# A change to a kernel

A Trainium2 kernel in raw Bass. Each change is traced through the code before it is run; then its result is given, and at the end why.

## The inputs

From the reference program:

~~~python
D_MODEL = 1024
BATCH = 1
SEQ = 512
DEPTH = 2
GRID_W = 64
CTX_LEN = 256
N_MIXERS = 2
D_FF = 4 * D_MODEL
N_MOD = 6
NORM_EPS = 1e-6
MLA_HEADS = 8
MLA_NOPE = 128
MLA_ROPE = 64
MLA_V = 128
MLA_Q_RANK = 384
MLA_KV_RANK = 256
ROPE_BASE = 10000.0
Q_BLOCK = 128
GLA_HEADS = 4
GLA_DK = D_MODEL // 2 // GLA_HEADS
GLA_DV = D_MODEL // GLA_HEADS
GLA_GATE_RANK = 16
GLA_TAU = 16.0
GLA_CHUNK = 64
N_MIXERS_2 = 4
DN_ALPHA = (2.0 * DEPTH) ** 0.25
DN_BETA = (8.0 * DEPTH) ** -0.25
LN_EPS = 1e-5
GDN_HEADS = 8
GDN_DK = D_MODEL // GDN_HEADS
GDN_DV = D_MODEL // GDN_HEADS
GDN_CONV = 4
GDN_CHUNK = 64
RET_HEADS = 4
RET_DK = D_MODEL // RET_HEADS
RET_DV = 2 * D_MODEL // RET_HEADS
RET_CHUNK = 128
RET_ROPE_BASE = 10000.0
GMLP_CHUNK = 128
GMLP_WIDTH = 2 * D_MODEL
GMLP_GROUPS = 8
SB_HEADS = 16
SB_DH = D_MODEL // SB_HEADS
SB_BLOCK = 128
FFN_HIDDEN = ((8 * D_MODEL // 3 + 255) // 256) * 256
FFN_CONV = 3
F32 = jnp.float32
_drawn_inputs = setup_inputs
def setup_inputs(seed=0):
    out = dict(first_inputs(seed))
    for name, value in second_inputs(seed + 1).items():
        if name != "x":
            out[name + "_2"] = value
    return out
def setup_inputs(seed=0):
    import zlib
    import numpy as np
    out = dict(_drawn_inputs(seed))
    spreads = {}
    factors = {'mla_g_q': 8.0,
     'mla_g_kv': 5.35,
     'gla_b_gate': 3.069,
     'gla_g_o': 51.139,
     'cond_b_2': 34.928,
     'ada_b_2': 4.539,
     'ffn_conv_b_2': 8.0,
     'gdn_norm_w_2': 21.352}
    for name, (base, spread) in spreads.items():
        noise = np.random.default_rng([zlib.crc32(name.encode()), seed]).standard_normal(out[name].shape)
        drawn = base * np.exp(spread * noise) if base else spread * noise
        out[name] = jnp.asarray(drawn.astype(out[name].dtype))
    for name, factor in factors.items():
        out[name] = (out[name] * factor).astype(out[name].dtype)
    return out
~~~

## The kernel

This version passes the check below. Parts that the changes do not touch are left out, as marked.

~~~python
import numpy as np
import concourse.bass as bass
from concourse import mybir
from contextlib import ExitStack
ACT = mybir.ActivationFunctionType
ALU = mybir.AluOpType
F32 = mybir.dt.float32
U32 = mybir.dt.uint32
XY = mybir.AxisListType.XY
P = 128
D = 1024
DB = D // P
CTX, SEQ = 256, 512
T = CTX + SEQ
HALF = T // 2
# ... lines 16 to 19 left out
MLA_H, NOPE, ROPE, Q_RANK, KV_RANK = 8, 128, 64, 384, 256
GLA_H, GLA_DV, GATE_RANK = 4, 256, 16
# ... lines 22 to 25 left out
LT = SEQ // P
# ... lines 27 to 29 left out
for _name, _n in [
    ("ada_b", 96), ("c", 8), ("c_ctx", 8), ("c_2", 8), ("cond_b", 8),
    ("ada_b_2", 96), ("ln_g_2", 32),
    ("norm_g", 64), ("ln_b_2", 32), ("mla_g_q", 3), ("mla_g_kv", 2), ("gla_b_gate", 8), ("gla_g_o", 2),
# ... lines 34 to 38 left out
    VEC[_name] = (_rows // P, _rows % P, _n)
    _rows += _n
VEC_TILES = _rows // P
STAGES = [
# ... lines 43 to 49 stand in the diff
    ("ret_head", 4, 4, 12), ("ret_out", 1, 4, 8),
    ("ffn1_up", 11, 2, 2), ("ffn1_down", 4, 2, 2),
]
GROUP0, UNIT0, GROUPS, UNITS = {}, {}, {}, {}
_g = _u = 0
for _s, _n, _gi, _ui in STAGES:
    GROUP0[_s], UNIT0[_s], GROUPS[_s], UNITS[_s] = _g, _u, _gi, _ui
# ... lines 57 to 62 left out
MOD_AT = 512 - 96
# ... lines 64 to 72 left out
class Steps:
    def __init__(self, eng, sem):
        self.eng, self.sem, self.n, self.it, self.per, self.local = eng, sem, 0, None, 0, 0
    def did(self, ins):
        ins.then_inc(self.sem, 1)
        if self.it is None:
            self.n += 1
        else:
            self.local += 1
    def settle(self):
        v = self.n if self.it is None else self.it * self.per + (self.n + self.local)
        self.eng.wait_ge(self.sem, v)
    def enter(self, it, per):
        self.it, self.per, self.local = it, per, 0
    def leave(self, iterations):
        assert self.local == self.per, (self.local, self.per)
        self.n, self.it = self.n + iterations * self.per, None
def first_and_second_block(nc, A, out):
    ctx = ExitStack()
    with ctx:
        def sb(name, shape, dt=F32):
            return ctx.enter_context(nc.sbuf_tensor(name, shape, dt))
        def sem(name):
            return ctx.enter_context(nc.semaphore(name))
        xT = sb("xT", [P, DB, T])
        hT = sb("hT", [P, DB, T])
        arena = sb("arena", [P, FFB * T])
        wring = [sb(f"wring{s}", [P, 4096]) for s in range(2)]
        base_tab = sb("base_tab", [P, 2 * P])
        ident, ones = base_tab[:, 0:P], base_tab[:, P:2 * P]
# ... lines 103 to 107 left out
        eps = sb("eps", [P, 2])
        sq = sb("sq", [P, 2, T])
        rstd = sb("rstd", [P, T])
        gate1 = sb("gate1", [P, DB, 2, GATE_RANK])
        gate2 = sb("gate2", [GATE_RANK, 2, P])
# ... lines 113 to 117 left out
        sc = ctx.enter_context(nc.psum_tensor("sc", [P, 2, 2, 512], F32))
        at = [0]
        def carve(*shape):
            n = int(np.prod(shape))
            a = arena[:, at[0]:at[0] + n]
            at[0] += n
            assert at[0] <= FFB * T, at[0]
            if len(shape) == 1:
                return a
            names = " ".join(f"a{i}" for i in range(len(shape)))
            return a.rearrange(f"p ({names}) -> p {names}", **{f"a{i}": s for i, s in enumerate(shape)})
# ... lines 129 to 131 left out
        o_tok = carve(LT, D)
        at[0] = 0
        hid = carve(FFB, T)
        relu = sq
# ... lines 136 to 154 left out
        small = carve(2, 4)
        at[0] = 0
        hgate = carve(2, T)
        g_q = carve(SEQ)
# ... lines 159 to 167 stand in the diff
        g_et = carve(2, 12)
        g_dec = carve(2, QT)
        g_qt = carve(2, SEQ)
        g_kt = carve(2, SEQ)
        g_ke = carve(2, T)
        g_qS = carve(2, SEQ)
        g_kE = carve(2, T)
        g_kEt = carve(2, 5 * P)
        g_AT = carve(2, SEQ)
        g_S = carve(2, 5, GLA_DV)
# ... lines 178 to 209 left out
        r_s = carve(LT, SEQ)
        r_o = carve(4, SEQ)
        r_out = carve(16, SEQ)
        mod_w = [a.rearrange("p (k n) -> p k n", k=MOD_K)
                 for a in (tab[:, 0:512], tab[:, 512:1024], tab[:, 1024:1536], rstd[:, 0:512])]
        mod_acc = tab[:, 1536:2048].rearrange("p (s v n) -> p s v n", s=2, v=2)
        mod_psum = sc[:, 1, 1, :]
        rot2, dup, rotdup = tab[:, 0:P], tab[0:64, P:2 * P], tab[0:64, 2 * P:3 * P]
        rcos, rsin = tab[:, 384:384 + SEQ], tab[:, 896:896 + SEQ]
        keep64, tri_fb = tab[:, 0:T], tab[:, T:T + 2 * P]
# ... lines 220 to 225 left out
        gate2_in = sem("gate2_in")
# ... lines 227 to 229 left out
        acc_ready = sem("acc_ready")
# ... lines 231 to 243 left out
        n_mean, n_cent = sem("n_mean"), sem("n_cent")
        lat_ready, krope_ready = sem("lat_ready"), sem("krope_ready")
        qrope_ready, s_ready = sem("qrope_ready"), sem("s_ready")
        p_max, p_exp, p_ready = sem("p_max"), sem("p_exp"), sem("p_ready")
# ... lines 248 to 253 stand in the diff
        d_sq, d_std, d_norm, d_diff = sem("d_sq"), sem("d_std"), sem("d_norm"), sem("d_diff")
        d_exp, d_lt, d_lm, d_qe = sem("d_exp"), sem("d_lt"), sem("d_lm"), sem("d_qe")
        d_init, d_rr, d_done, d_glr = sem("d_init"), sem("d_rr"), sem("d_done"), sem("d_glr")
        f_conv, f_silu = sem("f_conv"), sem("f_silu")
        r_rotd, r_cent, r_sq, r_done = sem("r_rotd"), sem("r_cent"), sem("r_sq"), sem("r_done")
        o_turned, o_moved = sem("o_turned"), sem("o_moved")
        def unit(stage, j):
            return acc[:, (UNIT0[stage] + j) % 2]
        def flat(a):
            return a.rearrange("p a n -> p (a n)")
        def halves(a):
            return a.rearrange("p (h n) -> p h n", h=2)
# ... lines 266 to 271 left out
        def finished(eng, stage, it, j):
            eng.wait_ge(acc_ready, UNIT0[stage] + j + 1 + it * UNITS[stage])
        def emptied(eng, stage, it, j):
            u = UNIT0[stage] + j
            eng.wait_ge(acc_free[u % 2], u // 2 + 1 + it * (UNITS[stage] // 2))
        def claim(eng, stage, it, j):
            u = UNIT0[stage] + j
            if u >= 2:
                eng.wait_ge(acc_free[u % 2], u // 2 + it * (UNITS[stage] // 2))
        def free(ins, stage, j):
            ins.then_inc(acc_free[(UNIT0[stage] + j) % 2], 1)
# ... lines 283 to 288 left out
        def dyncol(name, i):
            t, r, _ = VEC[name]
            return cols[:, t, bass.ds(i + r, 1)]
        def mod_slot(i, q):
            return (MOD_Q * i + q) % MOD_SLOTS
        def piece(phase, it, i, by=1):
# ... lines 295 to 312 left out
        def _(sp):
            def slot_free(stage, it, j):
                g = GROUP0[stage] + j
                if g >= 2:
                    sp.wait_ge(w_used, g + it * GROUPS[stage])
                return g % 2
            def load(stage, it, j, src, k, n):
                s = slot_free(stage, it, j)
                dst = wring[s][:, 0:k * n].rearrange("p (k n) -> p k n", k=k)
                sp.dma_start(dst, src).then_inc(w_loaded[s], 16)
# ... lines 323 to 327 left out
            def in_columns(stage, w, n, k):
# ... lines 329 to 333 left out
                with sp.Fori(0, its) as it:
                    for j in range(2):
                        load(stage, it, j, wv[:, :, bass.ds(it * (2 * n) + j * n, n)], k, n)
            def down(stage, w, k, phase=None):
                wv = blocks(w)
                if phase is not None:
                    sp.wait_ge(n_mul, (16, 32, 40)[phase])
                with sp.Fori(0, 4) as it:
                    for j in range(2):
# ... lines 343 to 345 left out
                        for i in range(j * MOD_UNIT, (j + 1) * MOD_UNIT):
                            for q in range(MOD_Q):
                                s = mod_slot(i, q)
                                sp.wait_ge(mod_used[s], piece(phase, it, i))
                                sp.dma_start(mod_w[s], aw[phase + 1][:, MOD_K * q:MOD_K * (q + 1), bass.ds(
# ... lines 351 to 355 left out
            with sp.Fori(0, MLA_H // 2) as it:
# ... lines 357 to 361 left out
                    load("mla_pair", it, 4 + j, cw[:, :, bass.ds(it * 256 + j * P, P)], DB, P)
            in_columns("mla_out", A["mla_w_o"][0], 512, DB)
            in_columns("mlp0_up", A["mlp_w1"][0], 512, DB)
            down("mlp0_down", A["mlp_w2"][0], FFB, 0)
# ... lines 366 to 372 stand in the diff
                load("gla_head", it, 2, gv[:, :, bass.ds(it * GLA_DV, GLA_DV)], DB, GLA_DV)
                load("gla_head", it, 3, gr[:, :, bass.ds(it * GLA_DV, GLA_DV)], DB, GLA_DV)
            in_columns("gla_out", A["gla_w_o"][0], 512, DB)
            in_columns("mlp1_up", A["mlp_w1"][1], 512, DB)
            sp.wait_ge(g_done, GLA_H + 1)
            down("mlp1_down", A["mlp_w2"][1], FFB, 1)
            gi = blocks(A["gdn_w_in_2"])
            with sp.Fori(0, GDN_H // 2) as it:
# ... lines 381 to 383 left out
            def ffn(i):
                up = blocks(A["ffn_up_2"][i])
                with sp.Fori(0, HIDB // 2) as it:
                    for j in range(2):
                        load(f"ffn{i}_up", it, j, up[:, :, bass.ds(it * 256 + j * HID, 256)], DB, 256)
                if i == 0:
                    sp.wait_ge(d_done, GDN_H // 2 + 1)
# ... lines 391 to 393 left out
            with sp.Fori(0, RET_H) as it:
# ... lines 395 to 402 left out
            for t in range(LT):
                sp.wait_ge(o_moved, t + 1)
                sp.dma_start(out[0, t * P:(t + 1) * P, :], o_tok[:, t, :]).then_inc(out_done, 16)
            sp.wait_ge(out_done, 16 * LT)
        @block.tensor
        def _(pe):
            def group(stage, it, j, k, n):
                s = loaded(pe, stage, it, j)
                begun[0] = True
                return wring[s][:, 0:k * n].rearrange("p (k n) -> p k n", k=k)
            begun = [False]
            def mm(o, lhsT, rhs, start, stop):
                ins = pe.matmul(o, lhsT, rhs, start=start, stop=stop)
                if begun[0]:
                    ins.then_inc(w_used, 1)
                    begun[0] = False
                return ins
            def linear(u, w, m, x, n, nk, rows=P, at=0):
                for k in range(nk):
                    if n == T:
                        for h in range(2):
                            last = mm(u[at:at + rows, h, 0:HALF], w[:, k, m:m + rows],
                                      x(k)[:, h * HALF:(h + 1) * HALF], k == 0, k == nk - 1)
                    else:
                        last = mm(u[at:at + rows, 0, 0:n], w[:, k, m:m + rows], x(k), k == 0, k == nk - 1)
                return last
# ... lines 429 to 445 left out
            seq_h = lambda k: hT[:, k, CTX:T]
            all_h = lambda k: hT[:, k, :]
# ... lines 448 to 518 left out
            with pe.Fori(0, MLA_H // 2) as it:
                wq = group(S, it, 0, 3, 384)
                for j, m in ((0, 0), (1, 192)):
                    claim(pe, S, it, j)
                    linear(unit(S, j), wq, m, lambda k: cq[:, k, :], T, 3).then_inc(acc_ready, 1)
                claim(pe, S, it, 2)
                linear(unit(S, 2), wq, 128, lambda k: cq[:, k, :], T, 3, rows=64)
                linear(unit(S, 2), wq, 320, lambda k: cq[:, k, :], T, 3, rows=64, at=64).then_inc(acc_ready, 1)
                wkv = group(S, it, 1, 2, 512)
                for j, m in ((3, 0), (4, 256)):
                    claim(pe, S, it, j)
                    linear(unit(S, j), wkv, m, lambda k: ckv[:, k, :], T, 2).then_inc(acc_ready, 1)
# ... lines 531 to 581 left out
            def out_proj(stage, x, n, nk, per):
                for j in range(8):
                    if j % per == 0:
                        w = group(stage, 0, j // per, nk, per * P)
                    claim(pe, stage, 0, j)
                    linear(unit(stage, j), w, (j % per) * P, x, n, nk).then_inc(acc_ready, 1)
            emptied(pe, "mla_pair", 3, 33)
            out_proj("mla_out", lambda k: attn[:, k, :], T, DB, 4)
            def mlp(i, n, x, h):
                up = f"mlp{i}_up"
                with pe.Fori(0, 4) as it:
                    for j in range(8):
                        if j % 4 == 0:
                            w = group(up, it, j // 4, DB, 512)
                        claim(pe, up, it, j)
                        linear(unit(up, j), w, (j % 4) * P, x, n, DB).then_inc(acc_ready, 1)
# ... lines 598 to 605 left out
            mlp(0, T, all_h, lambda k: hid[:, k, :])
# ... lines 607 to 610 left out
            for d in range(2):
                claim(pe, "gla_gate", 0, d)
                linear(unit("gla_gate", d), gate1[:, :, d, :], 0, all_h, T, DB,
                       rows=GATE_RANK).then_inc(acc_ready, 1)
# ... lines 615 to 658 stand in the diff
                        u = unit(S, 10 + 2 * d + i // 4)
                        last = pe.matmul(u[:, (i % 4) // 2, (i % 2) * 256:(i % 2) * 256 + 256],
# ... lines 661 to 681 stand in the diff
                        pe.matmul(o, g_v[:, 2 + t, v], g_AT[:, 1, tok], start=False, stop=False)
# ... lines 683 to 693 stand in the diff
            square_sum("h1m", SEQ)
            pe.wait_ge(h_ready, 32)
            mlp(1, SEQ, seq_h, lambda k: hid[:, k, 0:SEQ])
            square_sum("y1m", SEQ)
            pe.wait_ge(h_ready, 40)
            pe.wait_ge(ab_in, 48)
            for j in range(2):
                claim(pe, "gdn_gate", 0, j)
                linear(unit("gdn_gate", j), w_ab, 8 * j, seq_h, SEQ, DB, rows=GDN_H).then_inc(acc_ready, 1)
            pe.wait_ge(tab_in, 48)
            pe.wait_ge(d_rows, 2)
            for r in range(2):
                for c in range(LT):
                    last = pe.transpose(sc[:, 1, 0, (r * LT + c) * 8:(r * LT + c) * 8 + 8],
# ... lines 708 to 710 left out
            pe.matmul(sc[:, 1, 1, 0:32], last_row, d_col[:, 1].rearrange("p c h -> p (c h)"), start=True,
                      stop=True).then_inc(d_cols, 1)
            S = "gdn_pair"
            tiles = [(e, c) for e in range(2) for c in range(LT)]
            with pe.Fori(0, GDN_H // 2) as it:
                for j in range(3):
                    w = group(S, it, j, DB, 256)
                    claim(pe, S, it, j)
                    for e in range(2):
                        for k in range(DB):
                            last = mm(unit(S, j)[:, e, :], w[:, k, e * P:(e + 1) * P], seq_h(k), k == 0, k == DB - 1)
                    last.then_inc(acc_ready, 1)
                w = group(S, it, 3, DB, 256)
                for e in range(2):
                    claim(pe, S, it, 3 + e)
                    linear(unit(S, 3 + e), w, e * P, seq_h, SEQ, DB).then_inc(acc_ready, 1)
                for r in range(2):
                    pe.wait_ge(d_masked, it * 2 + r + 1)
                    claim(pe, S, it, 5 + r)
                    for e in range(2):
                        last = pe.matmul(unit(S, 5 + r)[:, e, :], ones[0:GDN_H, :], sq[0:GDN_H, e, 0:SEQ],
# ... lines 732 to 771 left out
                for c in range(LT):
# ... lines 773 to 779 left out
                    pe.wait_ge(d_rr, it * LT + c + 1)
# ... lines 781 to 893 left out
        def _(act):
            st = Steps(act, act_step)
            f = act.activation
            def squares(name, src, n, ready=None):
                _, b0, nb = NORMS[name]
                for b in range(nb):
# ... lines 900 to 903 left out
                    f(sq[:, (b0 + b) % 2, 0:n], src(b), ACT.Square).then_inc(n_sq, 1)
            def deviation(name, n, width, e=0):
# ... lines 906 to 908 left out
                f(o, i, ACT.Sqrt, scale=1.0 / width, bias=eps[:, e:e + 1]).then_inc(n_std, 1)
            def affine(l, q, n, mul0):
                for b in range(DB):
                    act.wait_ge(n_mul, mul0 + b + 1)
                    if n == T:
                        f(hT[:, b, 0:CTX], hT[:, b, 0:CTX], ACT.Identity, scale=dcol[:, l, q, b, 1:2],
                          bias=mod[:, l, 24 * (q // 2) + b, 1:2])
                    f(hT[:, b, CTX:T], hT[:, b, CTX:T], ACT.Identity, scale=dcol[:, l, q, b, 0:1],
                      bias=mod[:, l, 24 * (q // 2) + b, 0:1]).then_inc(h_ready, 1)
            def modulate(l, q, x0):
                for b in range(DB):
                    act.wait_ge(x_ready, x0 + b + 1)
                    f(hT[:, b, CTX:T], xT[:, b, CTX:T], ACT.Identity, scale=dcol[:, l, q, b, 0:1],
                      bias=mod[:, l, 24 * (q // 2) + b, 0:1]).then_inc(h_ready, 1)
            def layer_norm_out(l, i, mul0):
                for b in range(DB):
                    act.wait_ge(n_mul, mul0 + b + 1)
                    f(xT[:, b, CTX:T], xT[:, b, CTX:T], ACT.Identity, scale=col("ln_g_2", (2 * l + i) * DB + b),
                      bias=col("ln_b_2", (2 * l + i) * DB + b)).then_inc(x_ready, 1)
# ... lines 928 to 931 left out
            def const(dst, src, s):
                act.dma_start(dst, src).then_inc(s, 16)
# ... lines 934 to 947 left out
            f(cs[:, :, 1], vec("c_ctx", 0, DB), ACT.Silu).then_inc(c_ready, 1)
            for b in range(DB):
                act.wait_ge(x_turned, b + 1)
                f(xT[:, b, :], flat(sc[:, b % 2])[:, 0:T], ACT.Copy).then_inc(x_moved, 1)
# ... lines 952 to 962 left out
            scale = (NOPE + ROPE) ** -0.5
            with act.Fori(0, MLA_H // 2) as it:
                for n in range(2 * QT):
# ... lines 966 to 970 left out
                    f(o, i, ACT.Exp, bias=small[:, n % 2, 1:2], scale=scale,
                      accum_out=small[:, n % 2, 2:3]).then_inc(p_exp, 1)
            def mlp(i, n):
                up = f"mlp{i}_up"
                with act.Fori(0, 4) as it:
                    for j in range(8):
# ... lines 977 to 979 left out
                        if n == T:
                            ins = f(halves(relu[:, j % 2, :]), u[:, :, 0:HALF], ACT.Relu)
# ... lines 982 to 985 left out
            for k in range(DB):
                last = f(cs[:, k, 2:3], cs[:, k, 2:3], ACT.Silu, bias=col("cond_b", k))
            last.then_inc(e_ready, 1)
            y_all = lambda b: hT[:, b, :]
            y_seq = lambda b: hT[:, b, CTX:T]
            x_all = lambda b: xT[:, b, :]
            x_seq = lambda b: xT[:, b, CTX:T]
# ... lines 993 to 1003 left out
            squares("h1", x_all, T, x_at(8))
            deviation("h1", T, D)
            act.wait_ge(mod_ready, 3)
            affine(1, 0, T, 16)
# ... lines 1008 to 1040 stand in the diff
            squares("h1m", x_seq, SEQ, x_at(16))
            deviation("h1m", SEQ, D)
            affine(1, 2, SEQ, 24)
            mlp(1, SEQ)
# ... lines 1045 to 1051 left out
            f(a_dt[:, 2:3], a_dt[:, 0:1], ACT.Exp).then_inc(d_ga, 1)
# ... lines 1053 to 1055 left out
            st.did(f(sq[0:GDN_H, 0, 0:SEQ], rstd[0:GDN_H, 0:SEQ], ACT.Abs))
            st.settle()
            st.did(f(sq[0:GDN_H, 0, 0:SEQ], sq[0:GDN_H, 0, 0:SEQ], ACT.Exp, scale=-1.0))
            st.settle()
            f(sq[0:GDN_H, 0, 0:SEQ], sq[0:GDN_H, 0, 0:SEQ], ACT.Ln, bias=1.0).then_inc(d_ga, 1)
            act.wait_ge(d_glr, 1)
            f(d_col[:, 2], d_col[:, 1], ACT.Exp)
            f(d_col[:, 4], d_col[:, 4], ACT.Exp)
            f(d_col[:, 3], d_col[:, 3], ACT.Exp).then_inc(d_ga, 1)
            S = "gdn_pair"
            with act.Fori(0, GDN_H // 2) as it:
                for j in range(3):
                    finished(act, S, it, j)
                    act.wait_ge(d_conv, it * 3 + max(2, j + 1))
                    free(f(d_cp[:, j % 2, :, 3:SEQ + 3], unit(S, j), ACT.Copy), S, j)
                act.wait_ge(d_done, it * 1 + 1)
                for e in range(2):
                    finished(act, S, it, 3 + e)
                    free(f(d_z[:, e, :], unit(S, 3 + e)[:, 0, :], ACT.Silu), S, 3 + e)
                for j, x in enumerate((d_q, d_k, d_v)):
                    act.wait_ge(d_conv, it * 3 + j + 3)
                    f(x, x, ACT.Silu).then_inc(d_silu, 1)
# ... lines 1078 to 1080 left out
                for r, (x, y) in enumerate(((d_q, d_Y), (d_k, d_U))):
# ... lines 1082 to 1084 left out
                    f(sq[:, :, 0:SEQ], x, ACT.Square).then_inc(d_sq, 1)
# ... lines 1086 to 1088 left out
                f(d_ET, d_ET, ACT.Exp).then_inc(d_exp, 1)
                finished(act, S, it, 12)
                f(d_v, d_gcR, ACT.Exp).then_inc(d_exp, 1)
# ... lines 1092 to 1101 left out
                f(sq[:, :, 0:SEQ], d_o, ACT.Square).then_inc(d_sq, 1)
# ... lines 1103 to 1108 left out
            def ffn(i):
                up = f"ffn{i}_up"
                with act.Fori(0, HIDB // 2) as it:
# ... lines 1112 to 1115 left out
                    f(gsilu, gconv, ACT.Silu).then_inc(f_silu, 1)
# ... lines 1117 to 1146 left out
        def _(dve):
            st = Steps(dve, dve_step)
            tt, ts, stt, cp = dve.tensor_tensor, dve.tensor_scalar, dve.scalar_tensor_tensor, dve.tensor_copy
            MUL, ADD, SUB, MIN, MAX = ALU.mult, ALU.add, ALU.subtract, ALU.min, ALU.max
# ... lines 1151 to 1155 left out
            def normed(name, n):
                reciprocal_of(name, n)
                for b in range(DB):
                    tt(hT[:, b, T - n:T], xT[:, b, T - n:T], rstd[:, 0:n], MUL).then_inc(n_mul, 1)
            def residual(name, n, l, q):
# ... lines 1161 to 1164 left out
                for b in range(DB):
                    if n == T:
                        stt(xT[:, b, 0:CTX], hT[:, b, 0:CTX], dcol[:, l, q, b, 1:2], xT[:, b, 0:CTX], MUL, ADD)
                    stt(xT[:, b, CTX:T], hT[:, b, CTX:T], dcol[:, l, q, b, 0:1], xT[:, b, CTX:T],
                        MUL, ADD).then_inc(x_ready, 1)
            dve.memset(eps[:, 0:1], 1e-6).then_inc(relu_free, 1)
            dve.memset(eps[:, 1:2], 1e-5 / ALPHA ** 2).then_inc(relu_free, 1)
# ... lines 1172 to 1177 left out
            def modulation(l, i0, i1, nv, src=None):
                if src is None:
                    src = mod_psum[:, MOD_AT:MOD_AT + 48 * nv].rearrange("p (i v) -> p i v", v=nv)
# ... lines 1181 to 1185 left out
                for q, (m, plus) in enumerate(((1, 1.0), (2, 0.0), (4, 1.0), (5, 0.0))):
                    if not i0 <= m < i1:
                        continue
                    for v in range(nv):
                        src = mod[:, l, m * DB:(m + 1) * DB, v]
# ... lines 1191 to 1237 left out
            for name, x, nb, g in (("cq", cq, 3, "mla_g_q"), ("ckv", ckv, 2, "mla_g_kv")):
                reciprocal_of(name, T)
                for b in range(nb):
                    stt(x[:, b, :], x[:, b, :], col(g, b), rstd[:, :], MUL, MUL).then_inc(lat_ready, 1)
            S = "mla_pair"
            scale = (NOPE + ROPE) ** -0.5
            with dve.Fori(0, MLA_H // 2) as it:
# ... lines 1245 to 1261 left out
                tt(qr[:, CTX:T], qr[:, CTX:T], ktmp, ADD).then_inc(qrope_ready, 1)
                for n in range(2 * QT + 1):
                    e, t, s = n // QT, n % QT, n % 2
                    if n < 2 * QT:
# ... lines 1266 to 1269 left out
                        ts(small[:, s, 1:2], small[:, s, 0:1], -scale, None, MUL).then_inc(p_max, 1)
# ... lines 1271 to 1275 left out
                    if n < 2 * QT:
# ... lines 1277 to 1280 left out
                        ts(prob[:, s, 0:w], prob[:, s, 0:w], small[:, s, 3:4], None, MUL).then_inc(p_ready, 1)
# ... lines 1282 to 1306 left out
            def mlp(i, n):
# ... lines 1308 to 1314 left out
                with dve.Fori(0, 4) as it:
                    st.enter(it, MOD_IT * MOD_Q * (MOD_K - 1))
                    for j in range(2):
# ... lines 1318 to 1320 left out
                        if n == T:
                            ins = cp(hT[:, bass.ds(it * 2 + j, 1), :].rearrange("p a (h n) -> p (a h) n", h=2),
                                     unit(down, j)[:, :, 0:HALF])
                        else:
                            ins = cp(hT[:, bass.ds(it * 2 + j, 1), CTX:T], unit(down, j)[:, 0:1, :])
# ... lines 1326 to 1336 left out
            for d in range(2):
                finished(dve, "gla_gate", 0, d)
                free(cp(halves(hgate[0:GATE_RANK, d, :]), unit("gla_gate", d)[0:GATE_RANK, :, 0:HALF]), "gla_gate", d)
            dve.memset(g_AT[:, :, :], 0.0).then_inc(g_done, 1)
            dve.wait_ge(g_done, 1)
            dve.wait_ge(tab_in, 32)
            S = "gla_head"
# ... lines 1344 to 1373 stand in the diff
                    st.settle()
                    q4, s4 = (x[:, d, :].rearrange("p (t a n) -> p t a n", a=2, n=64) for x in (g_qt, g_qS))
                    e4, k4 = (x[:, d, :].rearrange("p (t a n) -> p t a n", a=2, n=64) for x in (g_ke, g_kE))
                    et = g_et[:, d, :].rearrange("p (t a) -> p t a", a=2)
                    near, far = (0, 1) if d == 0 else (1, 0)
                    cp(s4[:, :, near], q4[:, :, near])
                    tt(s4[:, :, far], q4[:, :, far], et[:, 2:QT, near].unsqueeze(2).to_broadcast([P, LT, 64]), MUL)
# ... lines 1381 to 1393 stand in the diff
                        else:
                            ins = stt(g_S[:, d, i, :], g_S[:, d, i - 1, :], g_dec[:, d, t:t + 1], p, MUL, ADD)
                        if i == 3:
                            free(ins, S, 10 + 2 * d)
                            emptied(dve, S, it, 10 + 2 * d)
                        elif i == 4:
# ... lines 1400 to 1413 stand in the diff
                    st.did(stt(g_o[:, b, :], g_o[:, b, :], col("gla_g_o", b), rstd[:, 0:SEQ], MUL, MUL))
                st.settle()
                tt(g_out[:, bass.ds(it * 2, 2), :], g_o, g_r, MUL).then_inc(g_done, 1)
            st.leave(GLA_H)
            out_y("gla_out", SEQ)
# ... lines 1419 to 1424 left out
            free(ts(rstd[0:GDN_H, 0:SEQ], unit("gdn_gate", 0)[0:GDN_H, 0, :], a_dt[:, 1:2], None, ADD), "gdn_gate", 0)
            dve.wait_ge(d_ga, 2)
            st.did(stt(rstd[0:GDN_H, 0:SEQ], rstd[0:GDN_H, 0:SEQ], 0.0, sq[0:GDN_H, 0, 0:SEQ], MAX, ADD))
            st.settle()
            st.did(ts(rstd[0:GDN_H, 0:SEQ], rstd[0:GDN_H, 0:SEQ], a_dt[:, 2:3], -1.0, MUL, MUL))
            st.settle()
            dve.wait_ge(tab_in, 48)
            dve.tensor_tensor_scan(d_row[:, 1, :], keep128[0:GDN_H, :], rstd[0:GDN_H, 0:SEQ], 0.0, MUL, ADD).then_inc(d_rows, 1)
# ... lines 1433 to 1435 left out
            cp(d_col[:, 0:2].rearrange("p r c h -> p (r c h)"), sc[:, 1, 0, 0:64]).then_inc(d_gc, 1)
            dve.wait_ge(d_gc, 1)
            dve.wait_ge(d_cols, 2)
            gl = sc[:, 1, 1, 0:32].rearrange("p (c h) -> p c h", c=LT)
            cp(d_col[:, 4], gl)
            tt(d_col[:, 3], gl, d_col[:, 1], SUB).then_inc(d_glr, 1)
            dve.wait_ge(d_ga, 3)
            st.did(ts(d_col[:, 2], d_col[:, 2], -1.0, None, MUL))
            st.settle()
# ... lines 1445 to 1451 left out
            with dve.Fori(0, GDN_H // 2) as it:
# ... lines 1453 to 1478 left out
                stt(d_q, d_q, P ** -0.5, d_Y, MUL, MUL).then_inc(d_norm, 1)
# ... lines 1480 to 1498 left out
                cp(chunks(d_U), c8(ident)).then_inc(d_init, 1)
# ... lines 1500 to 1578 left out
            def layer_norm(name, i):
                dve.wait_ge(n_mean, i + 1)
                for b in range(DB):
                    stt(xT[:, b, CTX:T], sc[:, 0, 1, :], -1.0 / D, xT[:, b, CTX:T], MUL, ADD).then_inc(n_cent, 1)
                reciprocal_of(name, SEQ)
                for b in range(DB):
                    tt(xT[:, b, CTX:T], xT[:, b, CTX:T], rstd[:, 0:SEQ], MUL).then_inc(n_mul, 1)
# ... lines 1586 to 1620 left out
            with dve.Fori(0, RET_H) as it:
                st.enter(it, 10)
                for i in range(2):
# ... lines 1624 to 1632 left out
                    tt(ob, ob, r_tmp[:, 1, :], ADD).then_inc(r_rotd, 1)
# ... lines 1634 to 1669 left out
            for t in range(LT):
                dve.wait_ge(o_turned, t + 1)
                cp(o_tok[:, t, :], flat(sc[:, t % 2])).then_inc(o_moved, 1)
# ... lines 1673 to 1694 left out
    last = np.zeros((P, P), f)
# ... lines 1696 to 1728 left out
~~~

## The check

Each version is built for the chip and then run in the instruction-level simulator with its race detector on. The run must end, and the outputs must be finite and agree with the reference within bounds. A version can fail by a data race, a semaphore race, a deadlock, NaN or inf, wrong values, a read of memory that it has not written, or a refusal by the build. The simulator fills memory that was never written with NaN and refuses most reads of bytes that still belong to an earlier tile.

## Change 1, to the kernel above

~~~diff
--- before.py
+++ after.py
@@ -43,7 +43,7 @@
     ("ada", 1, 4, 0),
     ("mla_in", 1, 2, 6), ("mla_rope", 1, 0, 2), ("mla_pair", 4, 6, 34), ("mla_out", 1, 2, 8),
     ("mlp0_up", 4, 2, 8), ("mlp0_down", 4, 2, 2),
-    ("gla_gate", 1, 0, 2), ("gla_head", 4, 4, 18), ("gla_out", 1, 2, 8),
+    ("gla_gate", 1, 0, 2), ("gla_head", 4, 4, 16), ("gla_out", 1, 2, 8),
     ("mlp1_up", 4, 2, 8), ("mlp1_down", 4, 2, 2),
     ("gdn_gate", 1, 0, 2), ("gdn_pair", 4, 4, 50), ("gdn_out", 1, 2, 8),
     ("ffn0_up", 11, 2, 2), ("ffn0_down", 4, 2, 2),
@@ -159,9 +159,9 @@
         g_k = carve(T)
         g_v = carve(QT, GLA_DV)
         g_r = carve(2, SEQ)
-        g_zl = carve(2, T)
-        g_z, g_l = g_zl[:, 0, :], g_zl[:, 1, :]
-        g_o = g_zl[:, :, 0:SEQ]
+        g_z = carve(2, T)
+        g_l = carve(T)
+        g_o = g_z[:, :, 0:SEQ]
         g_g = carve(T)
         g_G = carve(T)
         g_tot = carve(2, 12)
@@ -248,6 +248,7 @@
         relu_free = sem("relu_free")
         gl_ready, gG_ready, gE_ready = sem("gl_ready"), sem("gG_ready"), sem("gE_ready")
         gk_ready, gsq_ready = sem("gk_ready"), sem("gsq_ready")
+        gr_ready, gss_ready, gdev_ready = sem("gr_ready"), sem("gss_ready"), sem("gdev_ready")
         g_done = sem("g_done")
         d_rows, d_cols, d_ga, d_gc = sem("d_rows"), sem("d_cols"), sem("d_ga"), sem("d_gc")
         d_masked, d_conv, d_silu = sem("d_masked"), sem("d_conv"), sem("d_silu")
@@ -366,7 +367,7 @@
             gq, gk, gv, gr = (blocks(A[n][0]) for n in ("gla_w_q", "gla_w_k", "gla_w_v", "gla_w_r"))
             w2 = A["gla_w_gate2"][0].rearrange("d r n -> r d n")
             with sp.Fori(0, GLA_H) as it:
-                sp.wait_ge(acc_ready, UNIT0["gla_head"] - UNITS["gla_head"] + 8 + it * UNITS["gla_head"])
+                sp.wait_ge(acc_ready, UNIT0["gla_head"] - UNITS["gla_head"] + 2 + it * UNITS["gla_head"])
                 sp.dma_start(gate2[:, :, :], w2[:, :, bass.ds(it * P, P)]).then_inc(gate2_in, 16)
                 load("gla_head", it, 0, gq[:, :, bass.ds(it * P, P)], DB, P)
                 load("gla_head", it, 1, gk[:, :, bass.ds(it * P, P)], DB, P)
@@ -615,44 +616,50 @@
             emptied(pe, "gla_gate", 0, 1)
             S = "gla_head"
             with pe.Fori(0, GLA_H) as it:
+                pe.wait_ge(gate2_in, it * 16 + 16)
+                for d in range(2):
+                    claim(pe, S, it, d)
+                    for h in range(2):
+                        last = pe.matmul(unit(S, d)[:, h, 0:HALF], gate2[:, d, :],
+                                         hgate[0:GATE_RANK, d, h * HALF:(h + 1) * HALF], start=True, stop=True)
+                    last.then_inc(acc_ready, 1)
                 w = group(S, it, 0, DB, P)
-                claim(pe, S, it, 0)
-                linear(unit(S, 0), w, 0, seq_h, SEQ, DB).then_inc(acc_ready, 1)
+                claim(pe, S, it, 2)
+                linear(unit(S, 2), w, 0, seq_h, SEQ, DB).then_inc(acc_ready, 1)
                 w = group(S, it, 1, DB, P)
-                claim(pe, S, it, 1)
-                linear(unit(S, 1), w, 0, all_h, T, DB).then_inc(acc_ready, 1)
+                claim(pe, S, it, 3)
+                linear(unit(S, 3), w, 0, all_h, T, DB).then_inc(acc_ready, 1)
                 w = group(S, it, 2, DB, GLA_DV)
                 for j in range(3):
-                    claim(pe, S, it, 2 + j)
+                    claim(pe, S, it, 4 + j)
                     for i in range(2):
                         t = 2 * j + i
                         for k in range(DB):
-                            last = mm(unit(S, 2 + j)[:, i, 0:GLA_DV], hT[:, k, t * P:(t + 1) * P], w[:, k, :],
+                            last = mm(unit(S, 4 + j)[:, i, 0:GLA_DV], hT[:, k, t * P:(t + 1) * P], w[:, k, :],
                                       k == 0, k == DB - 1)
-                    last.then_inc(acc_ready, 1)
-                w = group(S, it, 3, DB, GLA_DV)
-                claim(pe, S, it, 5)
-                for b in range(2):
-                    for k in range(DB):
-                        last = mm(unit(S, 5)[:, b, :], w[:, k, b * P:(b + 1) * P], seq_h(k), k == 0, k == DB - 1)
-                last.then_inc(acc_ready, 1)
-                pe.wait_ge(gate2_in, it * 16 + 16)
-                for d in range(2):
-                    claim(pe, S, it, 6 + d)
-                    for h in range(2):
-                        last = pe.matmul(unit(S, 6 + d)[:, h, 0:HALF], gate2[:, d, :],
-                                         hgate[0:GATE_RANK, d, h * HALF:(h + 1) * HALF], start=True, stop=True)
                     last.then_inc(acc_ready, 1)
                 order = ([0, 1, 2, 3, 4], [1, 0, 5, 4, 3])
                 for d in range(2):
                     pe.wait_ge(gk_ready, it * 2 + d + 1)
-                    claim(pe, S, it, 8 + d)
+                    claim(pe, S, it, 7 + d)
                     for i, t in enumerate(order[d]):
-                        last = pe.transpose(flat(unit(S, 8 + d))[:, i * P:(i + 1) * P],
+                        last = pe.transpose(flat(unit(S, 7 + d))[:, i * P:(i + 1) * P],
                                             g_kE[:, d, t * P:(t + 1) * P], ident)
                     last.then_inc(acc_ready, 1)
+                claim(pe, S, it, 9)
                 for d in range(2):
-                    emptied(pe, S, it, 8 + d)
+                    u = unit(S, 9)[:, d, :]
+                    for t in range(LT):
+                        a, b = t * P, t * P + 64
+                        pe.matmul(u[:, a:a + P], g_kt[:, d, a:a + P], g_qt[:, d, a:a + P], start=True, stop=True)
+                        src, dst = (a, b) if d == 0 else (b, a)
+                        last = pe.matmul(u[64 * d:64 * d + 64, dst:dst + 64], g_ke[:, d, CTX + src:CTX + src + 64],
+                                         g_qt[:, d, dst:dst + 64], start=True, stop=True)
+                last.then_inc(acc_ready, 1)
+                for d in range(2):
+                    emptied(pe, S, it, 7 + d)
+                    if d == 0:
+                        emptied(pe, S, it, 6)
                     for i, t in enumerate(order[d]):
                         if i in (0, 4):
                             claim(pe, S, it, 10 + 2 * d + i // 4)
@@ -661,21 +668,16 @@
                                          g_kEt[:, d, i * P:(i + 1) * P], g_v[:, t, :], start=True, stop=True)
                         if i in (3, 4):
                             last.then_inc(acc_ready, 1)
-                claim(pe, S, it, 14)
-                for d in range(2):
-                    u = unit(S, 14)[:, d, :]
+                w = group(S, it, 3, DB, GLA_DV)
+                for b in range(2):
+                    for k in range(DB):
+                        last = mm(sc[:, 0, b, :], w[:, k, b * P:(b + 1) * P], seq_h(k), k == 0, k == DB - 1)
+                last.then_inc(gr_ready, 1)
+                emptied(pe, S, it, 9)
+                for b in range(2):
+                    claim(pe, S, it, 14 + b)
                     for t in range(LT):
-                        a, b = t * P, t * P + 64
-                        pe.matmul(u[:, a:a + P], g_kt[:, d, a:a + P], g_qt[:, d, a:a + P], start=True, stop=True)
-                        src, dst = (a, b) if d == 0 else (b, a)
-                        last = pe.matmul(u[64 * d:64 * d + 64, dst:dst + 64], g_ke[:, d, CTX + src:CTX + src + 64],
-                                         g_qt[:, d, dst:dst + 64], start=True, stop=True)
-                last.then_inc(acc_ready, 1)
-                emptied(pe, S, it, 14)
-                for b in range(2):
-                    claim(pe, S, it, 15 + b)
-                    for t in range(LT):
-                        o = unit(S, 15 + b)[:, 0, t * P:(t + 1) * P]
+                        o = unit(S, 14 + b)[:, 0, t * P:(t + 1) * P]
                         v = slice(b * P, (b + 1) * P)
                         tok = slice(t * P, (t + 1) * P)
                         pe.matmul(o, g_v[:, 2 + t, v], g_AT[:, 0, tok], start=True, stop=False)
@@ -683,11 +685,10 @@
                         pe.matmul(o, g_S[:, 0, 1 + t, v], g_qS[:, 0, tok], start=False, stop=False)
                         last = pe.matmul(o, g_S[:, 1, 4 - t, v], g_qS[:, 1, tok], start=False, stop=True)
                     last.then_inc(acc_ready, 1)
-                claim(pe, S, it, 17)
                 pe.wait_ge(gsq_ready, it * 1 + 1)
                 for b in range(2):
-                    last = pe.matmul(unit(S, 17)[:, 0, :], ones, sq[:, b, 0:SEQ], start=b == 0, stop=b == 1)
-                last.then_inc(acc_ready, 1)
+                    last = pe.matmul(sc[:, 1, 0, :], ones, sq[:, b, 0:SEQ], start=b == 0, stop=b == 1)
+                last.then_inc(gss_ready, 1)
             pe.wait_ge(g_done, GLA_H + 1)
             out_proj("gla_out", lambda k: g_out[:, k, :], SEQ, DB, 4)
             square_sum("y1", SEQ)
@@ -1008,33 +1009,34 @@
             S = "gla_head"
             with act.Fori(0, GLA_H) as it:
                 st.enter(it, 4)
-                finished(act, S, it, 0)
-                free(f(g_q, unit(S, 0)[:, 0, :], ACT.Copy, scale=P ** -0.5), S, 0)
-                finished(act, S, it, 1)
-                free(f(halves(g_k), unit(S, 1)[:, :, 0:HALF], ACT.Copy), S, 1)
-                act.wait_ge(g_done, it * 1 + 1)
-                finished(act, S, it, 5)
-                free(f(g_r, unit(S, 5), ACT.Silu), S, 5)
                 for d in range(2):
-                    emptied(act, S, it, 6 + d)
-                    st.did(f(g_l, g_z, ACT.Abs))
+                    emptied(act, S, it, d)
+                    st.did(f(g_l, g_z[:, d, :], ACT.Abs))
                     st.settle()
                     st.did(f(g_l, g_l, ACT.Exp, scale=-1.0))
                     st.settle()
                     f(g_l, g_l, ACT.Ln, bias=1.0).then_inc(gl_ready, 1)
+                    finished(act, S, it, 2 + d)
+                    if d == 0:
+                        free(f(g_q, unit(S, 2)[:, 0, :], ACT.Copy, scale=P ** -0.5), S, 2)
+                    else:
+                        free(f(halves(g_k), unit(S, 3)[:, :, 0:HALF], ACT.Copy), S, 3)
                     act.wait_ge(gG_ready, it * 2 + d + 1)
                     f(g_qt[:, d, :], g_G[:, CTX:T], ACT.Exp, scale=1 / 16)
                     f(g_kt[:, d, :], g_G[:, CTX:T], ACT.Exp, scale=-1 / 16)
-                    f(g_ke[:, d, :], g_z, ACT.Exp, scale=1 / 16)
+                    f(g_ke[:, d, :], g_z[:, d, :], ACT.Exp, scale=1 / 16)
                     f(g_et[:, d, :], g_tot[:, d, :], ACT.Exp, scale=1 / 16).then_inc(gE_ready, 1)
                 for d in range(2):
-                    finished(act, S, it, 8 + d)
-                    free(f(g_kEt[:, d, :], flat(unit(S, 8 + d))[:, 0:5 * P], ACT.Copy), S, 8 + d)
+                    finished(act, S, it, 7 + d)
+                    free(f(g_kEt[:, d, :], flat(unit(S, 7 + d))[:, 0:5 * P], ACT.Copy), S, 7 + d)
+                act.wait_ge(g_done, it * 1 + 1)
+                act.wait_ge(gr_ready, it * 1 + 1)
+                f(g_r, sc[:, 0], ACT.Silu)
+                emptied(act, S, it, 14)
                 emptied(act, S, it, 15)
-                emptied(act, S, it, 16)
                 f(sq[:, :, 0:SEQ], g_o, ACT.Square).then_inc(gsq_ready, 1)
-                finished(act, S, it, 17)
-                free(f(rstd[:, 0:SEQ], unit(S, 17)[:, 0, :], ACT.Sqrt, scale=1.0 / GLA_DV, bias=eps[:, 0:1]), S, 17)
+                act.wait_ge(gss_ready, it * 1 + 1)
+                f(rstd[:, 0:SEQ], sc[:, 1, 0, :], ACT.Sqrt, scale=1.0 / GLA_DV, bias=eps[:, 0:1]).then_inc(gdev_ready, 1)
             st.leave(GLA_H)
             squares("y1", y_seq, SEQ, y_at("gla_out"))
             deviation("y1", SEQ, D)
@@ -1344,30 +1346,32 @@
             c64 = lambda a: a.rearrange("p (c n) -> p c n", n=64)
             with dve.Fori(0, GLA_H) as it:
                 st.enter(it, 19)
-                for j in range(3):
-                    finished(dve, S, it, 2 + j)
-                    free(cp(g_v[:, 2 * j:2 * j + 2, :], unit(S, 2 + j)[:, :, 0:GLA_DV]), S, 2 + j)
                 for d in range(2):
-                    finished(dve, S, it, 6 + d)
-                    free(ts(halves(g_z), unit(S, 6 + d)[:, :, 0:HALF], dyncol("gla_b_gate", it * 1 + 4 * d), None, ADD), S, 6 + d)
+                    finished(dve, S, it, d)
+                    free(ts(halves(g_z[:, d, :]), unit(S, d)[:, :, 0:HALF], dyncol("gla_b_gate", it * 1 + 4 * d), None, ADD), S, d)
+                for d in range(2):
+                    emptied(dve, S, it, d)
                     dve.wait_ge(gl_ready, it * 2 + d + 1)
-                    st.did(stt(g_g, g_z, 0.0, g_l, MIN, SUB))
+                    st.did(stt(g_g, g_z[:, d, :], 0.0, g_l, MIN, SUB))
                     st.settle()
+                    if d == 1:
+                        dve.wait_ge(gE_ready, it * 2 + 1)
                     st.did(dve.tensor_tensor_scan(g_G, keep64, g_g, 0.0, MUL, ADD))
                     st.settle()
-                    if d == 0:
-                        st.did(cp(g_tot[:, 0, :], c64(g_G)[:, :, 63]))
-                        st.settle()
-                    else:
-                        st.did(cp(g_tot[:, 1, :], c64(g_G)[:, :, 63]))
+                    st.did(cp(g_tot[:, d, :], c64(g_G)[:, :, 63]))
+                    if d == 1:
                         st.did(tt(g_g, g_G, g_g, SUB))
                         st.settle()
                         st.did(tt(c64(g_G), g_tot[:, 1, :].unsqueeze(2).to_broadcast([P, 12, 64]), c64(g_g), SUB))
-                        st.settle()
-                    tt(c64(g_z), g_tot[:, d, :].unsqueeze(2).to_broadcast([P, 12, 64]), c64(g_G), SUB).then_inc(gG_ready, 1)
+                    st.settle()
+                    tt(c64(g_z[:, d, :]), g_tot[:, d, :].unsqueeze(2).to_broadcast([P, 12, 64]), c64(g_G), SUB).then_inc(gG_ready, 1)
+                def values(j):
+                    finished(dve, S, it, 4 + j)
+                    free(cp(g_v[:, 2 * j:2 * j + 2, :], unit(S, 4 + j)[:, :, 0:GLA_DV]), S, 4 + j)
+                for d in range(2):
                     dve.wait_ge(gE_ready, it * 2 + d + 1)
-                    emptied(dve, S, it, 0)
-                    emptied(dve, S, it, 1)
+                    emptied(dve, S, it, 2)
+                    emptied(dve, S, it, 3)
                     tt(g_qt[:, d, :], g_qt[:, d, :], g_q, MUL)
                     tt(g_kt[:, d, :], g_kt[:, d, :], g_k[:, CTX:T], MUL)
                     st.did(tt(g_ke[:, d, :], g_ke[:, d, :], g_k, MUL))
@@ -1381,13 +1385,16 @@
                     cp(k4[:, :, far], e4[:, :, far])
                     tt(k4[:, :, near], e4[:, :, near], et[:, :, far].unsqueeze(2).to_broadcast([P, QT, 64]), MUL)
                     tt(g_dec[:, d, :], et[:, :, 0], et[:, :, 1], MUL).then_inc(gk_ready, 1)
+                    if d == 0:
+                        values(0)
+                values(1)
+                values(2)
+                tri = tri_fb.bitcast(U32).rearrange("p (d n) -> p d n", d=2).unsqueeze(2).to_broadcast([P, 2, LT, P])
                 order = ([0, 1, 2, 3, 4], [1, 0, 5, 4, 3])
                 for d in range(2):
                     for i, t in enumerate(order[d]):
                         if i in (0, 4):
                             finished(dve, S, it, 10 + 2 * d + i // 4)
-                        if d == 1 and i == 4:
-                            finished(dve, S, it, 14)
                         p = unit(S, 10 + 2 * d + i // 4)[:, (i % 4) // 2, (i % 2) * 256:(i % 2) * 256 + 256]
                         if i == 0:
                             ins = cp(g_S[:, d, 0, :], p)
@@ -1400,14 +1407,14 @@
                             free(ins, S, 11 + 2 * d)
                         else:
                             st.did(ins)
+                            if d == 0 and i == 0:
+                                free(dve.copy_predicated(g_AT.rearrange("p d (t n) -> p d t n", n=P), tri,
+                                                         unit(S, 9).rearrange("p d (t n) -> p d t n", n=P)), S, 9)
                             st.settle()
-                tri = tri_fb.bitcast(U32).rearrange("p (d n) -> p d n", d=2).unsqueeze(2).to_broadcast([P, 2, LT, P])
-                free(dve.copy_predicated(g_AT.rearrange("p d (t n) -> p d t n", n=P), tri,
-                                         unit(S, 14).rearrange("p d (t n) -> p d t n", n=P)), S, 14)
                 for b in range(2):
-                    finished(dve, S, it, 15 + b)
-                    free(cp(g_o[:, b, :], unit(S, 15 + b)[:, 0, :]), S, 15 + b)
-                emptied(dve, S, it, 17)
+                    finished(dve, S, it, 14 + b)
+                    free(cp(g_o[:, b, :], unit(S, 14 + b)[:, 0, :]), S, 14 + b)
+                dve.wait_ge(gdev_ready, it * 1 + 1)
                 st.did(dve.reciprocal(rstd[:, 0:SEQ], rstd[:, 0:SEQ]))
                 st.settle()
                 for b in range(2):
~~~

### Trace

1. Hunks in order.
- `STAGES`: `gla_head` drops from 18 to 16 units; its groups stay at 4.
- Arena: `g_zl` becomes `g_z` (2,T) plus a separate `g_l` (T); `g_o` views `g_z`.
- Three semaphores: `gr_ready`, `gss_ready`, `gdev_ready`.
- sync: the gate2 wait offset goes from 8 to 2.
- PE: gates move to units 0,1; q,k to 2,3; v to 4..6; transposes to 7,8; scores to 9 (was 14); states stay in 10..13; r goes to `sc[:, 0]`; outputs to 14,15; square sum to `sc[:, 1, 0]`.
- ACT: q/k copies move inside the d loop; r and the deviation read `sc`.
- DVE: both gates come first, `values(j)` is interleaved, and `copy_predicated` moves to d=0, i=0.

2. Does the arena still fit? With QT=6, T=768, the printed carves in floats are hgate 1536, g_q 512, g_k 768, g_v 1536, g_r 1024, g_z 1536, g_l 768, g_g 768, g_G 768, small 24+24+12, g_qt 1024, g_kt 1024, g_ke 1536, g_qS 1024, g_kE 1536, g_kEt 1280, g_AT 1024, g_S 2560: 20284. The lines after `g_S` are left out. If `g_out` (8 x 512 = 4096) is carved there, the total is 24380 floats, or 97520 bytes, against 32 x 768 = 24576 floats, or 98304 bytes. It fits on that reading; the unseen carve lines decide the rest.

3. Step counts. DVE `st.enter(it, 19)`: d=0 gives stt, scan, cp (3); d=1 gives stt, scan, cp, tt, tt (5); g_ke twice (2); states at i=0,1,2 for both d (6); reciprocal 1; final stt 2. The sum is 19. ACT has Abs and Exp for two d, which is 4. Both match.

4. Accumulator ring. PE claims and increments `acc_ready` in the order 0..15. Frees are DVE 0,1, ACT 2,3, DVE 4,5,6, ACT 7,8, DVE 9..15: eight per parity, matching `UNITS // 2` = 8.
Can it deadlock? Unit 6 needs unit 4 freed by `values(0)`, which follows d=0's `gk_ready`. Unit 7 needs unit 5, freed by `values(1)` after d=1's `gk_ready`, which depends on ACT's `gE_ready` and units 2,3 only. Unit 8 needs `values(2)`, whose unit 6 is already issued. Unit 9 needs ACT's free of 7, unit 10 ACT's free of 8, and unit 11 the free of 9 at d=0, i=0, which comes before DVE asks for unit 11. No cycle appears.

5. Weights and gate2. At it=1 sync waits for UNIT0+2, meaning it=0's two gate units have finished, before overwriting `gate2`. Group 3's first use goes through `mm`, so `w_used` still rises four times per trip. At it=1 the gate2 DMA precedes the load that needs group 3 begun, so PE's wait for `gate2_in` 32 is met.

6. Gate buffers. ACT's d=1 Abs rewrites `g_l` only after `gG_ready` it*2+1, which follows DVE's d=0 stt. DVE's d=1 scan rewrites `g_G` after `dve.wait_ge(gE_ready, it * 2 + 1)`, behind ACT's reads of it. `g_z[:, d, :]` is overwritten in place after `gl_ready`, which follows Abs. `g_o` covers both halves of `g_z`, but DVE has by then waited for both `gE_ready` increments. These close.

7. `sc` reuse. At it=1 PE rewrites `sc[:, 0]` after `emptied` of units 7,8, freed by ACT behind it=0's Silu; ScalarE is strict FIFO by the Trainium skill's page on PSUM. `sc[:, 1, 0]` is rewritten after `gsq_ready`, behind ACT's previous Sqrt. `mod_psum` is `sc[:, 1, 1]`, another bank. `g_r` is rewritten after `g_done` it+1, so the previous product has read it.

8. Scores moved. `copy_predicated` reads unit 9 (both inputs and output were already in use in this form). DVE has waited for `finished` of unit 10, so `acc_ready` has passed unit 9. PE overwrites that slot only at unit 11, whose claim needs unit 9's free. The previous trip's reads of `g_AT` are behind `finished` of units 14,15. This closes.

9. The removed wait `emptied(pe, S, it, 14)` carried more than `g_AT`. In the old DVE order `copy_predicated` came after every state step, so its free also told PE that all of `g_S` was written. The new `emptied(pe, S, it, 9)` is met at d=0, i=0, when only `g_S[:, 0, 0]` has been written. What then orders the rest of `g_S` before the outputs?
PE's remaining waits for DVE's later frees are the claims. Claim 12 needs free 10 (d=0, i=3) and claim 13 needs free 11 (d=0, i=4), so `g_S[:, 0, 0..4]` is covered. Claim 14 needs free 12, attached by `free(ins, S, 10 + 2 * d)` to d=1, i=3, so `g_S[:, 1, 0..3]` is covered.
`g_S[:, 1, 4]` is written at d=1, i=4 with `free(ins, S, 11 + 2 * d)`, unit 13, in the other parity. Claim 15 is the first PE wait that needs that free.

10. Who reads `g_S[:, 1, 4]` first? In b=0, after claim 14 only: `pe.matmul(o, g_S[:, 1, 4 - t, v], g_qS[:, 1, tok], ...)` with t=0 reads `g_S[:, 1, 4, 0:128]`. DVE's stt writes `g_S[:, 1, 4, 0:256]` after it has itself passed `emptied(dve, S, it, 12)`, the same count that releases claim 14. So the write and the read both start from free 12 with no edge between them.
Does the r projection close it? Its 16 matmuls sit in between and lengthen PE's path, but `gr_ready` is PE to ACT and PE waits there only for its weights. It gives time, not order. Unit 13's `acc_ready` runs PE to DVE, the wrong direction. For b=1, claim 15 closes the same read.

11. Remaining places. `g_v` for the states and outputs is behind `emptied(pe, S, it, 6)`, and DVE frees 4 and 5 earlier in its FIFO. `gdev_ready` precedes DVE's reciprocal, and `emptied` of 14,15 precedes ACT's Square. At it+1 the state writes to `g_S` follow `finished` of unit 15, so only the read-after-write of step 10 is open.

12. The one fault is certain in structure on each of four trips: a DVE write and a PE read of `g_S[:, 1, 4, 0:128]` without an ordering wait. Whether stale values also appear depends on how long the r matmuls take. The forecast is that the race detector reports this pair first; a detector that flags only real overlap in time could let it by.

Verdict before the run: it fails with a data race (chance of passing: 8 in 100).

### Result

The version failed with a data race.

~~~text
RaceCondition: Single-core race (core 0)
READ(arena) without proper synchronization with prior op WRITE(arena) which is DVE instruction #1375, but this READ is only synchronized with DVE instructions through #1374.
Prior Instruction I-7261 : DVE TensorScalarPtr wait:S[acc_ready]>=R[DVE_tmp_7258] out=[dt.float32@arena_set+20028:[[24576, 128], [1, 256]]] in=[dt.float32@arena_set+19772:[[24576, 128], [1, 256]], dt.float32@arena_set+9273:[[24576, 128], [1, 1]], dt.float32@acc_set+1024:[[2048, 128], [1, 256]]] op0=AluOpType.mult reverse0=False op1=AluOpType.add reverse1=False apply_transpose=False is_tensor_scalar_addr=False is_scalar_tensor_tensor=True is_tensor_tensor_scan=False negate_second_output=False  update:S[acc_free1]++1
Current Instruction I-2709 :  PE Matmult out=[dt.float32@acc_set:[[2048, 128], [1, 128]]] in=[dt.float32@arena_set+13372:[[24576, 128], [1, 128]], dt.float32@arena_set+20028:[[24576, 128], [1, 128]]] start_tensor_calc=False stop_tensor_calc=True tile_size=(128, 128) tile_position=(0, 0) 
~~~

## Trying a fix

Steps 9 and 10 found it: DVE #1375 writes `g_S[:, 1, 4]` at arena offset 20028 and increments `acc_free1` as unit 13's free; PE's t=0, b=0 matmul reads 128 columns there, covered only through #1374, unit 12's free.

~~~diff
--- before.py
+++ after.py
@@ -674,5 +674,5 @@
                         last = mm(sc[:, 0, b, :], w[:, k, b * P:(b + 1) * P], seq_h(k), k == 0, k == DB - 1)
                 last.then_inc(gr_ready, 1)
-                emptied(pe, S, it, 9)
+                emptied(pe, S, it, 13)
                 for b in range(2):
                     claim(pe, S, it, 14 + b)
~~~

Unit 13's free is attached to the last state write, so PE now waits for all of `g_S`; the same semaphore's count also includes unit 9's free. DVE needs only units 10 to 13 issued, plus their claims, before giving it, so no cycle arises. Step counts, unit counts and space stay as they were. The remaining risk is a second fault behind the first, most likely around `sc` or a left-out line. Chance of passing: 88 in 100.

The patched version failed with a data race.

~~~text
RaceCondition: Single-core race (core 0)
WRITE(arena) without proper synchronization with prior op READ(arena) which is DVE instruction #1381, but this WRITE is only synchronized with DVE instructions through #1380.
Prior Instruction I-7282 : DVE TensorTensor out=[dt.float32@arena_set:R[DVE_tmp_7289][[24576, 128], [1, 1024]]] in=[dt.float32@arena_set+5376:[[24576, 128], [768, 2], [1, 512]], dt.float32@arena_set+4352:[[24576, 128], [1, 1024]]] op=AluOpType.mult  update:S[g_done]++1
[cut]
~~~

### A second try, on top of the first

The `g_S` race is gone; a second one that it hid now shows. DVE #1381 is the product into `g_out`: it reads `g_o` at arena offset 5376, which views `g_z`, and `g_r` at 4352. The writing instruction is cut. ACT waits for `g_done` before `g_r`, so the writer is very likely the next trip's gate `ts` into `g_z[:, 0, :]`, synchronized only through #1380. The old order wrote `g_z` from unit 6, whose claim rested on unit 4's free, a DVE copy issued after the product. The change moved the gates to units 0 and 1, whose claims need only units 14 and 15, freed before the product. Each trip must wait for the previous product ahead of both gate writes. `g_done` holds 1 from the memset plus one per trip. The printed rewrites of `g_G`, `g_tot` and `g_dec` have later waits.

~~~diff
--- before.py
+++ after.py
@@ -1347,4 +1347,5 @@
             with dve.Fori(0, GLA_H) as it:
                 st.enter(it, 19)
+                dve.wait_ge(g_done, it * 1 + 1)
                 for d in range(2):
                     finished(dve, S, it, d)
~~~

At trip `it` the wait asks for `it + 1`, met by the memset and the `it` earlier products, so it needs nothing from the current trip and cannot deadlock. It orders both gate writes after the product's reads of `g_o`. It is not a counted step, so 19 stands. The next `g_done` increment comes after the wait. The cut writer and a third fault behind this one are the remaining risks. Chance of passing: 86 in 100.

The patched version passed the check.

The run confirms both waits together, in the simulator and not on a chip. The first wait was also run alone and met the second race; the second was not run without the first. Each supplies a missing order, and no part of the change is taken back. The guess at the cut writer fits, since the wait ahead of the gate writes removes the report. `emptied(pe, S, it, 13)` also holds back unit 14's matmuls that precede the first read of `g_S[:, 1, 4]`, which do not need the last state write; it could stand just before the first read of `g_S[:, 1, 4]`.

## Why change 1 failed

The deciding rule comes from the Trainium skill's architecture overview: engines run in parallel and synchronize only through semaphores. Before the change, `emptied(pe, S, it, 14)` stood for a release issued behind every state write. The hazard is therefore real on a chip; stale state reaches the product if PE arrives early enough (not run).

The second fault lies within one engine. The check asks for a completed wait or an explicit drain even there: a write over bytes that an earlier DVE instruction reads has to follow a wait on a semaphore increment that comes no earlier than that read's completion, or an explicit drain. Before the change, the chain through PE's claim of the gate unit supplied it.

The trace in hindsight. The forecast named the pair that the detector reported first. Steps 9 and 10 decided it.

Steps 11 and 12 are each false in one claim, and step 4 in one. Step 4 says d=1's `gk_ready` depends on "`gE_ready` and units 2,3 only". DVE also runs `values(0)` first, which waits for `finished(dve, S, it, 4)`; PE issues unit 4 without needing d=1's `gk_ready`, so there is still no cycle.

The recounts of 20284, 24380, 97520, 19 and 16 hold. Step 2 rested in part on left-out carve lines. The result settles step 12's doubt about whether the detector needs real overlap in time: it reported the missing order.

Step 11's claim that "only the read-after-write of step 10 is open" is false, and so is step 12's "The one fault": the first try's run reported a second race, across trips. Step 6 followed `g_z` and `g_o` within one trip and did not ask what orders the next trip's first gate write after the product. The patched version adds that order and passed.

To carry over. When a release is moved earlier in one engine's program, list every buffer that waits on it were covering, and check that some wait ahead of the reader's first read still covers the write of the bytes read, down to the last loop index. When a loop's first write moves earlier, check it also against the last reads of the previous trip, those of the same engine included.
